# A change to a kernel

A Trainium2 kernel in Tile. Each change is traced through the code before it is run; then its result is given, and at the end why.

## The inputs

From the reference program:

~~~python
D_MODEL = 1024
BATCH = 1
SEQ = 1024
DEPTH = 1
D_MIX = D_MODEL
D_HYENA = D_MIX // 2
D_ATTN = D_MIX - D_HYENA
HEAD_DIM = 64
N_Q_HEADS = D_ATTN // HEAD_DIM
N_KV_HEADS = N_Q_HEADS // 4
GQA_GROUP = N_Q_HEADS // N_KV_HEADS
WINDOW = 128
BLOCK = 128
ROPE_THETA = 10000.0
HYENA_ORDER = 2
SHORT_CONV = 3
FILTER_EMB = 33
FILTER_HIDDEN = 64
N_DIRS = 2
DECAY_TARGET = 1e-2
FAST_DECAY_PCT = 0.3
SLOW_DECAY_PCT = 1.5
EPS = 1e-6
N_HY_PROJ = (HYENA_ORDER + 1) * D_HYENA
D_KV = N_KV_HEADS * HEAD_DIM
D_IN = N_HY_PROJ + D_HYENA + D_ATTN + 2 * D_KV + D_ATTN
kernel_name = "hymba_hyena_swa_hybrid_encoder"
F32 = jnp.float32
_drawn_inputs = setup_inputs
def setup_inputs(seed: int = 0) -> dict:
    key = jax.random.key(seed)
    ks = jax.random.split(key, 24)
    nrm = lambda k, shape, s: jax.random.normal(k, shape, F32) * s
    return {
        'x': nrm(ks[0], (BATCH, SEQ, D_MODEL), 1.0),
        'norm_g': 1.0 + nrm(ks[1], (DEPTH, D_MODEL), 0.02),
        'w_in': nrm(ks[2], (DEPTH, D_MODEL, D_IN), D_MODEL ** -0.5),
        'conv_w': nrm(ks[3], (DEPTH, SHORT_CONV, N_HY_PROJ), SHORT_CONV ** -0.5),
        'conv_b': nrm(ks[4], (DEPTH, N_HY_PROJ), 0.01),
        'filt_w1': nrm(ks[5], (DEPTH, FILTER_EMB, FILTER_HIDDEN), FILTER_EMB ** -0.5),
        'filt_b1': nrm(ks[6], (DEPTH, FILTER_HIDDEN), 0.1),
        'filt_w2': nrm(ks[7], (DEPTH, FILTER_HIDDEN, FILTER_HIDDEN), FILTER_HIDDEN ** -0.5),
        'filt_b2': nrm(ks[8], (DEPTH, FILTER_HIDDEN), 0.1),
        'filt_w3': nrm(ks[9], (DEPTH, FILTER_HIDDEN, FILTER_HIDDEN), FILTER_HIDDEN ** -0.5),
        'filt_b3': nrm(ks[10], (DEPTH, FILTER_HIDDEN), 0.1),
        'filt_w4': nrm(ks[11], (DEPTH, FILTER_HIDDEN, HYENA_ORDER * N_DIRS * D_HYENA), FILTER_HIDDEN ** -0.5),
        'filt_sin_freq': 1.0 + nrm(ks[12], (DEPTH, FILTER_HIDDEN), 0.02),
        'hyena_bias': nrm(ks[13], (DEPTH, HYENA_ORDER, D_HYENA), 1.0),
        'q_norm_g': 1.0 + nrm(ks[14], (DEPTH, HEAD_DIM), 0.02),
        'k_norm_g': 1.0 + nrm(ks[15], (DEPTH, HEAD_DIM), 0.02),
        'attn_sink': nrm(ks[16], (DEPTH, N_Q_HEADS), 0.5),
        'hy_out_norm_g': 1.0 + nrm(ks[17], (DEPTH, D_HYENA), 0.02),
        'attn_out_norm_g': 1.0 + nrm(ks[18], (DEPTH, D_ATTN), 0.02),
        'w_out': nrm(ks[19], (DEPTH, D_MIX, D_MODEL), D_MIX ** -0.5),
    }
def setup_inputs(seed=0):
    import zlib
    import numpy as np
    out = dict(_drawn_inputs(seed))
    spreads = {}
    factors = {'filt_sin_freq': 4.912,
     'q_norm_g': 8.0,
     'k_norm_g': 8.0,
     'attn_sink': 8.0,
     'hy_out_norm_g': 35.867,
     'attn_out_norm_g': 34.316,
     'conv_b': 4.243}
    for name, (base, spread) in spreads.items():
        noise = np.random.default_rng([zlib.crc32(name.encode()), seed]).standard_normal(out[name].shape)
        drawn = base * np.exp(spread * noise) if base else spread * noise
        out[name] = __import__('jax').numpy.asarray(drawn.astype(out[name].dtype))
    for name, factor in factors.items():
        out[name] = (out[name] * factor).astype(out[name].dtype)
    return out
~~~

## The kernel

This version passes the check below.

~~~python
import math
from contextlib import ExitStack
import numpy as np
import concourse.bass as bass
import concourse.tile as tile
from concourse import mybir
F32 = mybir.dt.float32
F32R = mybir.dt.float32r
BF16 = mybir.dt.bfloat16
I32 = mybir.dt.int32
AF = mybir.ActivationFunctionType
ALU = mybir.AluOpType
AX = mybir.AxisListType
PSUM = bass.MemoryType.PSUM
DRAM = bass.MemoryType.DRAM
P = 128
S = 1024
DM = 1024
R8 = 8
CH = 128
NEG = -1.0e30
EPS = 1e-6
NG, NF, NM, NT = 3, 3, 2, 1
PREP, LAG = 1, 10
XL, WR, SHARE0 = 2, 2, 6
SHARE = (1.1, 1.1, 1.1, 1.1)
RT = math.sqrt(0.5)
TWO_PI_A = 6.28125
TWO_PI_B = 2.0 * math.pi - 6.28125
MAGIC = 12582912.0
def view(ap, off, dims):
    return bass.AP(
        tensor=ap.tensor, offset=ap.offset + off, ap=[list(ap.ap[0])] + [list(d) for d in dims]
    )
class Kernel:
    def __init__(self, tc, a, out, dbg=None):
        self.tc, self.nc, self.a, self.out = tc, tc.nc, a, out
        self.dbg = dbg or {}
        self.n = 0
    def dump(self, name, ap):
        if name in self.dbg:
            self.nc.sync.dma_start(self.dbg[name], ap)
    def nm(self, s):
        self.n += 1
        return f"{s}_{self.n}"
    def rsqrt(self, pool, ssq, n, inv_n, steps=None):
        nc = self.nc
        v = pool.tile([P, n], F32, tag=f"rsv{n}", name=self.nm("rsv"))
        vh = pool.tile([P, n], F32, tag=f"rsh{n}", name=self.nm("rsh"))
        t = pool.tile([P, n], F32, tag=f"rst{n}", name=self.nm("rst"))
        y = pool.tile([P, n], F32, tag=f"rsy{n}", name=self.nm("rsy"))
        V = nc.vector
        ops = [
            lambda: V.tensor_scalar(out=v, in0=ssq, scalar1=inv_n, scalar2=EPS, op0=ALU.mult, op1=ALU.add),
            lambda: V.tensor_scalar(
                out=vh, in0=ssq, scalar1=-0.5 * inv_n, scalar2=-0.5 * EPS, op0=ALU.mult, op1=ALU.add
            ),
            lambda: V.tensor_scalar(
                out=y.bitcast(I32), in0=v.bitcast(I32), scalar1=-0.5, scalar2=float(0x5F3759DF),
                op0=ALU.mult, op1=ALU.add,
            ),
        ]
        if n == 1:
            newton = [lambda: V.tensor_scalar(out=t, in0=y, scalar1=y, scalar2=vh, op0=ALU.mult, op1=ALU.mult)]
        else:
            newton = [
                lambda: V.tensor_tensor(out=t, in0=y, in1=y, op=ALU.mult),
                lambda: V.tensor_tensor(out=t, in0=t, in1=vh, op=ALU.mult),
            ]
        newton.append(lambda: V.scalar_tensor_tensor(out=y, in0=t, scalar=1.5, in1=y, op0=ALU.add, op1=ALU.mult))
        ops += 3 * newton
        if steps is None:
            for f in ops:
                f()
        else:
            steps += ops
        return y
    def constants(self, cp):
        nc, a = self.nc, self.a
        self.ident = cp.tile([P, P], F32, name="ident")
        nc.sync.dma_start(self.ident, a["ident"])
        self.identr = cp.tile([P, P], F32R, name="identr")
        nc.scalar.copy(self.identr, self.ident)
        self.identb = cp.tile([P, P], BF16, name="identb")
        nc.scalar.copy(self.identb, self.ident)
        self.conv_w = cp.tile([P, 12, 3], F32, name="conv_w")
        nc.sync.dma_start(self.conv_w, a["conv_w"])
        self.conv_b = cp.tile([P, 12], F32, name="conv_b")
        nc.sync.dma_start(self.conv_b, a["conv_b"])
        self.gn = cp.tile([P, 8], F32, name="gn")
        nc.sync.dma_start(self.gn, a["out_g"])
        self.gx = cp.tile([P, 8], F32, name="gx")
        nc.scalar.dma_start(self.gx, a["norm_g"])
        self.ones = cp.tile([P, P], F32, name="ones")
        nc.vector.memset(self.ones, 1.0)
        self.zssq = cp.tile([P, 4, 8], F32, name="zssq")
    def load_x(self, xp):
        self.xt = []
        for h in range(2):
            xt = xp.tile([P, 8, 512], F32, tag="x", name=self.nm("x"), bufs=2)
            for k in range(0, 8, 2):
                self.nc.sync.dma_start(xt[:, k : k + 2], self.a["x_t"][h][:, k : k + 2])
            self.xt.append(xt)
    def prepare_x(self, h, xp, ps):
        nc = self.nc
        V = nc.vector
        xt = self.xt[h]
        acc = xp.tile([P, 512], F32, tag="xa", name=self.nm("xa"))
        for k in range(8):
            sq = xp.tile([P, 512], F32, tag="xsq", name=self.nm("xsq"), bufs=3)
            if k == 0:
                nc.scalar.activation(acc, xt[:, k], AF.Square)
            else:
                nc.scalar.activation(sq, xt[:, k], AF.Square)
                V.tensor_tensor(out=acc, in0=acc, in1=sq, op=ALU.add)
        pt = ps.tile([P, 4, 2], F32, tag="g", name=self.nm("xss"))
        for t in range(4):
            nc.tensor.matmul(
                pt[:, t, 0:1], acc[:, t * P : (t + 1) * P], self.ones[:, 0:1], start=True, stop=True
            )
        rstd = self.rsqrt(xp, pt[:, :, 0:1].rearrange("p a b -> p (a b)"), 4, 1.0 / DM)
        row = ps.tile([P, 512], F32, tag="g", name=self.nm("xr"))
        for t in range(4):
            dg = xp.tile([P, P], F32, tag="dg", name=self.nm("dg"), bufs=2)
            V.tensor_scalar(out=dg, in0=self.ident, scalar1=rstd[:, t : t + 1], scalar2=None, op0=ALU.mult)
            nc.tensor.matmul(row[:, t * P : (t + 1) * P], self.ones, dg, start=True, stop=True)
        sl = slice(512 * h, 512 * h + 512)
        for k in range(8):
            V.scalar_tensor_tensor(
                out=xt[:, k], in0=xt[:, k], scalar=self.gx[:, k : k + 1], in1=row, op0=ALU.mult, op1=ALU.mult
            )
            hi = self.h_hi[:, k, sl]
            nc.scalar.copy(hi, xt[:, k])
            e = nc.gpsimd if k % XL == XL - 1 else V
            e.tensor_tensor(out=self.h_lo[:, k, sl], in0=xt[:, k], in1=hi.bitcast(F32), op=ALU.subtract)
    def project(self, ct, evac):
        nc = self.nc
        raw = self.wp.tile([P, 8, P], F32, tag="wraw", name=self.nm("wraw"))
        nc.sync.dma_start(raw, self.a["w_in"][ct])
        hi = self.wp.tile([P, 8, P], F32R, tag="whi", name=self.nm("whi"))
        lo = self.wp.tile([P, 8, P], F32R, tag="wlo", name=self.nm("wlo"))
        nc.scalar.copy(hi, raw)
        self.wlo_engine.tensor_tensor(out=lo, in0=raw, in1=hi.bitcast(F32), op=ALU.subtract)
        for h in range(2):
            pt = self.pj.tile([P, 512], F32, tag="proj", name=self.nm("proj"))
            sl = slice(512 * h, 512 * h + 512)
            for k in range(8):
                nc.tensor.matmul(pt, hi[:, k], self.h_hi[:, k, sl], start=k == 0, stop=False)
                nc.tensor.matmul(pt, hi[:, k], self.h_lo[:, k, sl], start=False, stop=False)
                nc.tensor.matmul(pt, lo[:, k], self.h_hi[:, k, sl], start=False, stop=k == 7)
            evac(h, pt)
            yield 5.2
    def hyena_tile(self, n, s, sp, ps):
        nc = self.nc
        ct = 4 * n + s
        raw = sp.tile([P, S], F32, tag="raw", name=self.nm("hraw"))
        sc = sp.tile([P, S], F32, tag="sc", name=self.nm("hsc"))
        def evac(h, pt):
            nc.scalar.copy(raw[:, 512 * h : 512 * h + 512], pt)
        yield from self.project(ct, evac)
        w = self.conv_w
        nc.gpsimd.tensor_scalar(
            out=sc, in0=raw, scalar1=w[:, ct, 1:2], scalar2=self.conv_b[:, ct : ct + 1],
            op0=ALU.mult, op1=ALU.add,
        )
        for o, i, j in ((slice(1, S), slice(0, S - 1), 0), (slice(0, S - 1), slice(1, S), 2)):
            nc.vector.scalar_tensor_tensor(
                out=sc[:, o], in0=raw[:, i], scalar=w[:, ct, j : j + 1], in1=sc[:, o],
                op0=ALU.mult, op1=ALU.add,
            )
        taps = sc.rearrange("p (b a) -> p a b", a=8)
        u = raw.rearrange("p (a c) -> p a c", a=8)
        for h in range(2):
            pt = ps.tile([P, 4, P], F32, tag="g", name=self.nm("uT"))
            for k in range(4):
                t = 4 * h + k
                nc.tensor.transpose(pt[:, k, :], taps[:, t], self.ident)
            nc.scalar.copy(u[:, 4 * h : 4 * h + 4, :], pt)
        nc.sync.dma_start(self.hy[n, s], u)
    def gate_tile(self, c, sp):
        nc = self.nc
        raw = sp.tile([P, S], F32, tag="raw", name=self.nm("graw"))
        def evac(h, pt):
            nc.scalar.activation(raw[:, 512 * h : 512 * h + 512], pt, AF.Silu)
        yield from self.project((12 if c < 4 else 18) + c, evac)
        nc.scalar.mul(raw, raw, self.gn[:, c : c + 1])
        nc.sync.dma_start(self.gt[:, c], raw)
    def rope_table(self, qk, ap):
        nc, a = self.nc, self.a
        gq = ap.tile([P, 2, 64], F32, tag="gq", name=self.nm("gq"), bufs=2)
        nc.scalar.dma_start(gq, a["qk_g"][qk].partition_broadcast(P))
        tab = ap.tile([P, 2, 8, 64], F32, tag="tab", name=self.nm("tab"), bufs=2)
        nc.scalar.dma_start(tab, a["rope"])
        for cs in range(2):
            nc.vector.tensor_tensor(
                out=tab[:, cs], in0=tab[:, cs], in1=view(gq[:, cs], 0, [[0, 8], [1, 64]]), op=ALU.mult
            )
        return tab
    def pair_weights(self, p, ap):
        nc = self.nc
        hi = ap.tile([P, 2, 8, P], F32R, tag="phi", name=self.nm("phi"))
        lo = ap.tile([P, 2, 8, P], F32R, tag="plo", name=self.nm("plo"))
        for c in range(2):
            raw = self.wp.tile([P, 8, P], F32, tag="wraw", name=self.nm("praw"))
            nc.sync.dma_start(raw, self.a["w_in"][16 + 2 * p + c])
            nc.scalar.copy(hi[:, c], raw)
            self.wlo_engine.tensor_tensor(out=lo[:, c], in0=raw, in1=hi[:, c].bitcast(F32), op=ALU.subtract)
        return hi, lo
    def qkv_half(self, p, w, tab, half, sp, ap):
        nc = self.nc
        V = nc.vector
        hi, lo = w
        raw = sp.tile([P, S], F32, tag="raw", name=self.nm("qraw"))
        for n in range(2):
            pt = self.pj.tile([P, 2, 2, P], F32, tag="proj", name=self.nm("qkv"))
            for b in range(2):
                j = 4 * half + 2 * n + b
                tok = slice(j * P, (j + 1) * P)
                for k in range(8):
                    hh, hl = self.h_hi[:, k, tok], self.h_lo[:, k, tok]
                    nc.tensor.matmul(pt[:, b], hh, hi[:, :, k], start=k == 0, stop=False)
                    nc.tensor.matmul(pt[:, b], hh, lo[:, :, k], start=False, stop=False)
                    nc.tensor.matmul(pt[:, b], hl, hi[:, :, k], start=False, stop=k == 7)
            nc.scalar.copy(raw[:, 512 * n : 512 * n + 512], pt.rearrange("p a b c -> p (a b c)"))
            yield 5.2
        nh = 4 if p < 2 else 2
        x = raw.rearrange("p (j h d) -> p j h d", j=4, h=4)[:, :, 0:nh]
        m = sp.tile([P, S], F32, tag="sc", name=self.nm("qm"))
        m = view(m, 0, [[nh * 64, 4], [64, nh], [1, 64]])
        nc.scalar.activation(m, x, AF.Square)
        ssq = ap.tile([P, 4 * nh], F32, tag=f"qssq{nh}", name=self.nm("qssq"))
        V.tensor_reduce(out=ssq, in_=view(m, 0, [[64, 4 * nh], [1, 64]]), axis=AX.X, op=ALU.add)
        r = self.rsqrt(ap, ssq, 4 * nh, 1.0 / 64)
        if p < 2:
            V.tensor_scalar(out=r, in0=r, scalar1=0.125, scalar2=None, op0=ALU.mult)
        V.tensor_tensor(out=x, in0=x, in1=view(r[:], 0, [[nh, 4], [1, nh], [0, 64]]), op=ALU.mult)
        tab = tab[:, :, 4 * half : 4 * half + 4]
        for d in range(2):
            V.tensor_tensor(
                out=m[:, :, :, 32 * d : 32 * d + 32], in0=x[:, :, :, 32 - 32 * d : 64 - 32 * d],
                in1=view(tab[:, 1], 32 * d, [[64, 4], [0, nh], [1, 32]]), op=ALU.mult,
            )
        V.tensor_tensor(out=x, in0=x, in1=view(tab[:, 0], 0, [[64, 4], [0, nh], [1, 64]]), op=ALU.mult)
        V.tensor_tensor(out=x, in0=x, in1=m, op=ALU.add)
        dst = self.qd[4 * half : 4 * half + 4, :, 256 * p : 256 * p + 256].rearrange("j r c -> r j c")
        nc.sync.dma_start(dst, raw.rearrange("p (j c) -> p j c", j=4))
        yield 0.0
    def filter_mlp(self, mp, keep, ps):
        nc, a = self.nc, self.a
        zT = mp.tile([66, 512], F32, name="zT")
        nc.scalar.dma_start(zT, a["zT"])
        w1 = mp.tile([66, P], F32, name="w1")
        w23 = mp.tile([P, 2, P], F32, name="w23")
        nc.vector.memset(w1, 0.0)
        nc.vector.memset(w23, 0.0)
        fb = mp.tile([P, 4], F32, name="fb")
        for h in range(2):
            r = slice(64 * h, 64 * h + 64)
            nc.scalar.dma_start(w1[33 * h : 33 * h + 33, r], a["filt_w1"])
            nc.scalar.dma_start(w23[r, 0, r], a["filt_w2"])
            nc.scalar.dma_start(w23[r, 1, r], a["filt_w3"])
            nc.scalar.dma_start(fb[r, :], a["filt_b"])
        V = nc.vector
        h = None
        for l in range(3):
            pt = ps.tile([P, 512], F32, tag="g", name=self.nm("mlp"))
            if l == 0:
                nc.tensor.matmul(pt, w1, zT, start=True, stop=True)
            else:
                nc.tensor.matmul(pt, w23[:, l - 1, :], h, start=True, stop=True)
            y = mp.tile([P, 512], F32, tag="my", name=self.nm("my"))
            k = mp.tile([P, 512], F32, tag="mk", name=self.nm("mk"))
            V.tensor_scalar(
                out=y, in0=pt, scalar1=fb[:, l : l + 1], scalar2=fb[:, 3:4], op0=ALU.add, op1=ALU.mult
            )
            V.tensor_scalar(
                out=k, in0=y, scalar1=1.0 / (2.0 * math.pi), scalar2=MAGIC, op0=ALU.mult, op1=ALU.add
            )
            V.tensor_scalar(out=k, in0=k, scalar1=-MAGIC, scalar2=None, op0=ALU.add)
            V.scalar_tensor_tensor(out=y, in0=k, scalar=-TWO_PI_A, in1=y, op0=ALU.mult, op1=ALU.add)
            V.scalar_tensor_tensor(out=y, in0=k, scalar=-TWO_PI_B, in1=y, op0=ALU.mult, op1=ALU.add)
            V.tensor_scalar(
                out=y, in0=y, scalar1=3.1415925, scalar2=-3.1415925, op0=ALU.min, op1=ALU.max
            )
            h = mp.tile([P, 512], F32, tag="mh", name=self.nm("mh"), bufs=2)
            nc.scalar.activation(h, y, AF.Sin)
        hh = keep.tile([P, S], F32R, name="hh")
        hl = keep.tile([64, S], F32R, name="hl")
        self.hh, self.hl = hh, hl
        for n in range(2):
            cols, src = slice(512 * n, 512 * n + 512), h[64 * n : 64 * n + 64]
            for k in range(2):
                nc.scalar.copy(hh[64 * k : 64 * k + 64, cols], src)
            own = hh[64 * n : 64 * n + 64, cols]
            V.tensor_tensor(out=hl[:, cols], in0=src, in1=own.bitcast(F32), op=ALU.subtract)
        self.h3 = h
    def filter_weights(self, mp, keep, ps):
        nc, a = self.nc, self.a
        V = nc.vector
        h = self.h3
        w4 = mp.tile([64, 2, 2, 4, CH], F32, name="w4")
        nc.scalar.dma_start(w4, a["filt_w4"].rearrange("h (o d s c) -> h o d s c", o=2, d=2, s=4))
        wd = mp.tile([64, 2, 4, 2, CH], F32, name="wd")
        for o in range(2):
            for d, op in ((0, ALU.add), (1, ALU.subtract)):
                V.tensor_tensor(out=wd[:, o, :, d, :], in0=w4[:, o, 0], in1=w4[:, o, 1], op=op)
        self.wf = keep.tile([P, 2, 4, 2, CH], F32R, name="wf")
        nc.scalar.copy(self.wf[0:64], wd)
        V.tensor_tensor(out=self.wf[64:128], in0=wd, in1=self.wf[0:64].bitcast(F32), op=ALU.subtract)
        self.e0 = keep.tile([33, 512], F32, name="e0")
        hb = mp.tile([1, 2, 512], F32, name="hb")
        nc.scalar.dma_start(hb, a["hyena_bias"])
        for o in range(2):
            pt = ps.tile([1, 512], F32, tag="g", name=self.nm("e0p"))
            nc.tensor.matmul(pt, h[0:64, 0:1], w4[0:64, o, 0].rearrange("p s c -> p (s c)"), start=True, stop=True)
            V.tensor_tensor(out=self.e0[32 * o : 32 * o + 1], in0=pt, in1=hb[:, o], op=ALU.add)
    def filter_spectrum(self, o, s, fp, ps):
        nc = self.nc
        V = nc.vector
        ADD, SUB = ALU.add, ALU.subtract
        dec = fp.tile([P, 8, CH], F32, tag="dec", name=self.nm("dec"), bufs=1)
        nc.sync.dma_start(dec, self.a["decay"][s])
        eo = fp.tile([P, 8, 2, CH], F32, tag="eo", name=self.nm("eo"), bufs=1)
        wf = self.wf[:, o, s].rearrange("p e c -> p (e c)")
        for t in range(0, 8, 2):
            pt = ps.tile([P, 2, 2, CH], F32, tag="f", name=self.nm("gen"))
            for k in range(2):
                pf = pt[:, k].rearrange("p e c -> p (e c)")
                cols = slice((t + k) * P, (t + k + 1) * P)
                nc.tensor.matmul(pf, self.hh[:, cols], wf, start=True, stop=False)
                nc.tensor.matmul(pf, self.hl[:, cols], wf[0:64], start=False, stop=True)
            V.tensor_tensor(
                out=eo[:, t : t + 2], in0=pt, in1=view(dec[:, t], 0, [[CH, 2], [0, 2], [1, CH]]), op=ALU.mult
            )
            yield 1.1
        V.tensor_copy(eo[0:1, 0, 0, :], self.e0[32 * o : 32 * o + 1, s * CH : (s + 1) * CH])
        pos, neg = self.d, self.dn
        def dft(out, terms):
            for n, (m, t, e) in enumerate(terms):
                nc.tensor.matmul(out, m, eo[:, t, e], start=n == 0, stop=n == len(terms) - 1)
        def x_part(out, t):
            if t in (0, 4):
                dft(out[:, 0], [(pos[:, t, 0], t, 0)])
                dft(out[:, 1], [(pos[:, t, 1], t, 1)])
            else:
                dft(out[:, 0], [(pos[:, t, 0], t, 0), (pos[:, 8 - t, 0], 8 - t, 0)])
                dft(out[:, 1], [(pos[:, t, 1], t, 1), (pos[:, 8 - t, 1], 8 - t, 1)])
        def y_part(out, t):
            dft(out[:, 0], [(pos[:, t, 1], t, 0), (neg[:, 2 + t, :], 8 - t, 0)])
            dft(out[:, 1], [(neg[:, t - 1, :], t, 1), (pos[:, 8 - t, 0], 8 - t, 1)])
        def bank(a, b):
            pt = ps.tile([P, 2, 2, CH], F32, tag="f", name=self.nm("dft"))
            for k, (f, t) in enumerate((a, b)):
                f(pt[:, k], t)
            return pt
        def tmp(tag, n=2):
            return fp.tile([P, n, 2, CH], F32, tag=tag, name=self.nm(tag), bufs=1)
        def copied(pt):
            t = fp.tile([P, 2, 2, CH], F32, tag="c0", name=self.nm("fc"), bufs=2)
            nc.scalar.copy(t, pt)
            return t
        def tt(out, x, y, op):
            V.tensor_tensor(out=out, in0=x, in1=y, op=op)
        kt = fp.tile([P, 8, 2, CH], F32, tag="kt", name=self.nm("kt"), bufs=1)
        def two(q, r):
            return view(kt[:], q * 2 * CH, [[(r - q) * 2 * CH, 2], [1, 2 * CH]])
        flat = [[1, 2 * CH]]
        tq = tmp("t")
        x04 = copied(bank((x_part, 0), (x_part, 4)))
        tt(tq[:, 0], x04[:, 0], x04[:, 1], ADD)
        tt(tq[:, 1], x04[:, 0], x04[:, 1], SUB)
        xy2 = bank((x_part, 2), (y_part, 2))
        gh = fp.tile([P, 2, 2, 2, CH], F32, tag="b4", name=self.nm("gh"))
        tt(gh[:, 0], tq, xy2, ADD)
        tt(gh[:, 1], tq, xy2, SUB)
        yield 2.4
        xy1 = copied(bank((x_part, 1), (y_part, 1)))
        xy3 = bank((x_part, 3), (y_part, 3))
        uv = fp.tile([P, 2, 2, 2, CH], F32, tag="b4", name=self.nm("uv"))
        tt(uv[:, 0], xy1, xy3, ADD)
        tt(uv[:, 1], xy1, xy3, SUB)
        yield 1.4
        W = 2 * CH
        g01 = view(gh[:], 0, [[2 * W, 2]] + flat)
        h01 = view(gh[:], W, [[2 * W, 2]] + flat)
        uv0 = view(uv[:], 0, [[3 * W, 2]] + flat)
        tt(two(0, 2), g01, uv0, ADD)
        tt(two(4, 6), g01, uv0, SUB)
        uw = tmp("t")
        tt(uw[:, 0], uv[:, 1, 0], uv[:, 0, 1], ADD)
        tt(uw[:, 1], uv[:, 1, 0], uv[:, 0, 1], SUB)
        uwf = view(uw[:], 0, [[W, 2]] + flat)
        for q, r, c in ((1, 7, RT), (5, 3, -RT)):
            V.scalar_tensor_tensor(out=two(q, r), in0=uwf, scalar=c, in1=h01, op0=ALU.mult, op1=ADD)
        yield 3.2
        return kt
    def butterfly(self, s, d, out, inverse, bp):
        V = self.nc.vector
        ADD, SUB = ALU.add, ALU.subtract
        ef = bp.tile([P, 2, 2, 2, CH], F32, tag="b4", name=self.nm("ef"))
        ml = bp.tile([P, 2, 2, 2, CH], F32, tag="b4", name=self.nm("ml"))
        V.tensor_tensor(out=ef[:, 0], in0=s[:, 0:2], in1=s[:, 2:4], op=ADD)
        V.tensor_tensor(out=ef[:, 1], in0=s[:, 0:2], in1=s[:, 2:4], op=SUB)
        V.tensor_tensor(out=ml[:, 0], in0=d[:, 0:2], in1=d[:, 2:4, ::-1], op=ADD)
        V.tensor_tensor(out=ml[:, 1], in0=d[:, 0:2], in1=d[:, 2:4, ::-1], op=SUB)
        def dst(q0, c0, q1, c1):
            if inverse:
                q0, q1 = (8 - q0) % 8, (8 - q1) % 8
            o0, o1 = (2 * q0 + c0) * CH, (2 * q1 + c1) * CH
            return view(out[:], o0, [[o1 - o0, 2], [1, CH]])
        e0, f0, e1, f1 = ef[:, 0, 0], ef[:, 0, 1], ef[:, 1, 0], ef[:, 1, 1]
        ap_, mp_, am, mm = ml[:, 0, 0], ml[:, 0, 1], ml[:, 1, 0], ml[:, 1, 1]
        V.tensor_tensor(out=dst(0, 0, 0, 1), in0=e0, in1=f0, op=ADD)
        V.tensor_tensor(out=dst(4, 0, 4, 1), in0=e0, in1=f0, op=SUB)
        V.tensor_tensor(out=dst(2, 0, 6, 1), in0=e1, in1=f1[:, ::-1], op=ADD)
        V.tensor_tensor(out=dst(6, 0, 2, 1), in0=e1, in1=f1[:, ::-1], op=SUB)
        gp = bp.tile([P, 2, CH], F32, tag="gp", name=self.nm("gp"), bufs=1)
        gm = bp.tile([P, 2, CH], F32, tag="gm", name=self.nm("gm"), bufs=1)
        V.tensor_tensor(out=gp, in0=mp_, in1=mm[:, ::-1], op=ADD)
        V.tensor_tensor(out=gm, in0=mm, in1=mp_[:, ::-1], op=SUB)
        for o, c, x, y in (
            (dst(1, 0, 7, 1), RT, gp, ap_),
            (dst(5, 0, 3, 1), -RT, gp, ap_),
            (dst(7, 0, 1, 1), RT, gm, am),
            (dst(3, 0, 5, 1), -RT, gm, am),
        ):
            V.scalar_tensor_tensor(out=o, in0=x, scalar=c, in1=y, op0=ALU.mult, op1=ADD)
    def long_conv(self, kt, u, gate, out, bp, ps):
        nc = self.nc
        V = nc.vector
        ADD, SUB, MUL = ALU.add, ALU.subtract, ALU.mult
        def dft(t):
            pt = ps.tile([P, 2, 2, CH], F32, tag="f", name=self.nm("fw"))
            for k in range(2):
                for c in range(2):
                    nc.tensor.matmul(pt[:, k, c], self.d[:, t + k, c], u[:, t + k], start=True, stop=True)
            return pt
        sm = bp.tile([P, 4, 2, CH], F32, tag="b4", name=self.nm("sm"))
        df = bp.tile([P, 4, 2, CH], F32, tag="b4", name=self.nm("df"))
        for t in (0, 2):
            p0 = dft(t)
            c0 = bp.tile([P, 2, 2, CH], F32, tag="c0", name=self.nm("c0"), bufs=2)
            nc.scalar.copy(c0, p0)
            p4 = dft(t + 4)
            V.tensor_tensor(out=sm[:, t : t + 2], in0=c0, in1=p4, op=ADD)
            V.tensor_tensor(out=df[:, t : t + 2], in0=c0, in1=p4, op=SUB)
            yield 1.3
        x = bp.tile([P, 8, 2, CH], F32, tag="x", name=self.nm("X"))
        self.butterfly(sm, df, x, False, bp)
        yield 5.5
        y = bp.tile([P, 8, 2, CH], F32, tag="eo", name=self.nm("Y"), bufs=1)
        def spread(c):
            return view(kt[:], c * CH, [[2 * CH, 8], [0, 2], [1, CH]])
        V.tensor_tensor(out=y, in0=x, in1=spread(1), op=MUL)
        V.tensor_tensor(out=x, in0=x, in1=spread(0), op=MUL)
        yield 4.4
        V.tensor_tensor(out=x[:, :, 0], in0=x[:, :, 0], in1=y[:, :, 1], op=SUB)
        V.tensor_tensor(out=x[:, :, 1], in0=x[:, :, 1], in1=y[:, :, 0], op=ADD)
        sm = bp.tile([P, 4, 2, CH], F32, tag="b4", name=self.nm("ism"))
        df = bp.tile([P, 4, 2, CH], F32, tag="b4", name=self.nm("idf"))
        V.tensor_tensor(out=sm, in0=x[:, 0:4], in1=x[:, 4:8], op=ADD)
        V.tensor_tensor(out=df, in0=x[:, 0:4], in1=x[:, 4:8], op=SUB)
        yield 4.4
        v = bp.tile([P, 8, 2, CH], F32, tag="x", name=self.nm("V"))
        self.butterfly(sm, df, v, True, bp)
        yield 5.5
        for t in (0, 4):
            pt = ps.tile([P, 4, CH], F32, tag="f", name=self.nm("inv"))
            for k in range(4):
                for c in range(2):
                    nc.tensor.matmul(pt[:, k], self.di[:, t + k, c], v[:, t + k, c], start=c == 0, stop=c == 1)
            V.tensor_tensor(out=out[:, t : t + 4], in0=pt, in1=gate[:, t : t + 4], op=MUL)
            yield 0.6
    def hyena_quarter(self, s, bp, ps):
        nc = self.nc
        kt = self.kt
        def rows(tag, bufs):
            return bp.tile([P, 8, CH], F32, tag=tag, name=self.nm(tag), bufs=bufs)
        u, g1, g2 = rows("u", 2), rows("g", 2), rows("g", 2)
        for n, t in enumerate((u, g1, g2)):
            nc.sync.dma_start(t, self.hy[n, s])
        z = rows("u", 2)
        yield from self.long_conv(kt, u, g1, z, bp, ps)
        kt = yield from self.filter_spectrum(1, s, bp, ps)
        z2 = rows("u", 2)
        yield from self.long_conv(kt, z, g2, z2, bp, ps)
        for t in range(8):
            sq = bp.tile([P, 2, CH], F32, tag="gp", name=self.nm("zsq"), bufs=1)[:, 0]
            nc.scalar.activation(sq, z2[:, t], AF.Square, accum_out=self.zssq[:, s, t : t + 1])
        nc.sync.dma_start(self.zd[s], z2)
        if s < 3:
            self.kt = yield from self.filter_spectrum(0, s + 1, bp, ps)
    def attention_setup(self, ap):
        nc, a = self.nc, self.a
        V = nc.vector
        self.mask3 = ap.tile([P, 3, P], F32, name="mask3", bufs=1)
        nc.scalar.dma_start(self.mask3, a["mask_max"])
        mt = ap.tile([P, 3, P], F32, tag="mj", name="mt", bufs=1)
        nc.scalar.dma_start(mt[:, 0:2], a["mask_t"])
        self.mtb = ap.tile([P, 2, P], BF16, name="mtb", bufs=1)
        nc.scalar.copy(self.mtb, mt[:, 0:2])
        self.sink = ap.tile([P, 8], F32, name="sink", bufs=1)
        nc.scalar.dma_start(self.sink, a["attn_sink"].partition_broadcast(P))
        one = ap.tile([P, 2], F32, name="one", bufs=1)
        V.memset(one[:, 0:1], 1.0)
        V.memset(one[:, 1:2], 0.0)
        self.one = one
        self.kt1 = ap.tile([P, 2, S], F32R, name="kt1", bufs=1)
        self.kt2 = ap.tile([66, 2, S], F32R, name="kt2", bufs=1)
        self.vv = ap.tile([P, 8, 2, 66], F32, name="vv", bufs=1)
        nc.scalar.copy(self.vv[:, :, :, 64:66], view(one[:], 0, [[0, 16], [1, 2]]).rearrange("p (a b) c -> p a b c", a=8))
    def block_operands(self, j, ap, ps):
        nc = self.nc
        V = nc.vector
        raw = ap.tile([P, 12, 64], F32, tag="qkv", name=self.nm("qkv"))
        nc.sync.dma_start(raw.rearrange("p h d -> p (h d)"), self.qd[j])
        qq = ap.tile([P, 8, 130], F32R, tag="qq", name=self.nm("qq"), bufs=2)
        nc.scalar.copy(qq[:, :, 64:128], raw[:, 0:8])
        V.tensor_tensor(out=qq[:, :, 0:64], in0=raw[:, 0:8], in1=qq[:, :, 64:128].bitcast(F32), op=ALU.subtract)
        nc.scalar.copy(qq[:, :, 129:130], self.mask3[:, 1, 0:8].rearrange("p (a b) -> p a b", b=1))
        kk = ap.tile([P, 2, 194], F32R, tag="kk", name=self.nm("kk"), bufs=1)
        nc.scalar.copy(
            view(kk[:], 0, [[194, 2], [64, 2], [1, 64]]), view(raw[:, 8:10], 0, [[64, 2], [0, 2], [1, 64]])
        )
        V.tensor_tensor(out=kk[:, :, 128:192], in0=raw[:, 8:10], in1=kk[:, :, 0:64].bitcast(F32), op=ALU.subtract)
        nc.scalar.copy(kk[:, :, 192:194], view(self.one[:], 0, [[0, 2], [1, 2]]))
        nc.scalar.copy(self.vv[:, j, :, 0:64], raw[:, 10:12])
        for lo, n_, dst in ((0, P, self.kt1), (P, 66, self.kt2)):
            pt = ps.tile([P, 2, P], F32R, tag="m", name=self.nm("kT"))
            for g in range(2):
                nc.tensor.transpose(pt[0:n_, g], kk[:, g, lo : lo + n_], self.identr)
            nc.scalar.copy(dst[0:n_, :, j * P : (j + 1) * P], pt[0:n_].bitcast(F32))
        return qq
    def attention_max(self, j, qq, ap, ps):
        nc = self.nc
        V = nc.vector
        k0, k1 = max(j - 1, 0), min(j + 1, 7)
        nk = k1 - k0 + 1
        mask = self.mask3[:, 1 - (j - k0) : 1 - (j - k0) + nk]
        mx = ap.tile([P, 8], F32, tag="mx", name=self.nm("mx"))
        qa, qb = [], []
        for g in range(2):
            pt = ps.tile([P, 4, P], F32R, tag="m", name=self.nm("aT"))
            for h in range(4):
                nc.tensor.transpose(pt[:, h], qq[:, 4 * g + h, 0:128], self.identr)
            at = ap.tile([P, 4, P], F32R, tag="qa", name=self.nm("qa"), bufs=4)
            nc.scalar.copy(at, pt.bitcast(F32))
            qa.append(at)
        for g in range(2):
            for h in range(4):
                pm = ps.tile([P, 3, P], F32, tag="m", name=self.nm("smax"))
                nc.tensor.matmul(
                    pm[:, 0:nk].rearrange("p a b -> p (a b)"), qa[g][:, h],
                    self.kt1[:, g, k0 * P : (k1 + 1) * P], start=True, stop=True,
                )
                junk = ap.tile([P, 3, P], F32, tag="mj", name=self.nm("mj"), bufs=1)
                V.tensor_tensor_reduce(
                    out=junk[:, 0:nk], in0=pm[:, 0:nk], in1=mask, op0=ALU.add, op1=ALU.max,
                    scale=1.0, scalar=NEG, accum_out=mx[:, 4 * g + h : 4 * g + h + 1],
                )
        V.tensor_tensor(out=mx, in0=mx, in1=self.sink, op=ALU.max)
        negm = qq[:, :, 128:129].rearrange("p a b -> p (a b)")
        V.tensor_scalar(out=negm, in0=mx, scalar1=-1.0, scalar2=None, op0=ALU.mult)
        es = ap.tile([P, 8], F32, tag="es", name=self.nm("es"))
        V.tensor_tensor(out=es, in0=self.sink, in1=negm.bitcast(F32), op=ALU.add)
        nc.scalar.activation(es, es, AF.Exp)
        for g in range(2):
            pt = ps.tile([P, 4, P], F32R, tag="m", name=self.nm("bT"))
            for h in range(4):
                nc.tensor.transpose(pt[0:66, h], qq[:, 4 * g + h, 64:130], self.identr)
            bt = ap.tile([66, 4, P], F32R, tag="qb", name=self.nm("qb"), bufs=4)
            nc.scalar.copy(bt, pt[0:66].bitcast(F32))
            qb.append(bt)
        o = ap.tile([P, 8, 64], F32, tag="ao", name=self.nm("ao"), bufs=3)
        return j, k0, nk, qa, qb, es, o
    def attention_scores(self, blk, g, hp, ap, ps):
        nc = self.nc
        j, k0, nk, qa, qb, es, o = blk
        st = ps.tile([P, 4, 2 * P], F32, tag="st", name=self.nm("st"))
        av = qa[g][:, 2 * hp : 2 * hp + 2].rearrange("p a b -> p (a b)")
        bv = qb[g][:, 2 * hp : 2 * hp + 2].rearrange("p a b -> p (a b)")
        for n in range(nk):
            kb = k0 + n
            edge = 0 if kb < j else (1 if kb > j else None)
            keys = slice(kb * P, (kb + 1) * P)
            nc.tensor.matmul(st[:, n], self.kt1[:, g, keys], av, start=True, stop=False)
            nc.tensor.matmul(st[:, n], self.kt2[:, g, keys], bv, start=False, stop=edge is None)
            if edge is not None:
                nc.tensor.matmul(
                    st[:, n].rearrange("p (a b) -> p a b", a=2), self.identb,
                    view(self.mtb[:, edge], 0, [[0, 2], [1, P]]), start=False, stop=True,
                )
        pf = ap.tile([P, 3, 2 * P], F32, tag="pf", name=self.nm("pf"), bufs=3)
        nc.scalar.activation(pf[:, 0:nk], st[:, 0:nk], AF.Exp)
        return pf
    def attention_values(self, blk, g, hp, probs, ap, ps):
        nc = self.nc
        V = nc.vector
        j, k0, nk, qa, qb, es, o = blk
        pv = ps.tile([P, 2, 66], F32, tag="pv", name=self.nm("pv"))
        for h in range(2):
            for n in range(nk):
                cols = slice(h * P, (h + 1) * P)
                nc.tensor.matmul(pv[:, h], probs[:, n, cols], self.vv[:, k0 + n, g], start=n == 0, stop=n == nk - 1)
        h0 = 4 * g + 2 * hp
        den = ap.tile([P, 2], F32, tag="den", name=self.nm("den"))
        V.tensor_tensor(out=den, in0=pv[:, :, 64:65].rearrange("p a b -> p (a b)"), in1=es[:, h0 : h0 + 2], op=ALU.add)
        V.reciprocal(den, den)
        V.tensor_tensor(
            out=o[:, h0 : h0 + 2], in0=pv[:, :, 0:64], in1=view(den[:], 0, [[1, 2], [0, 64]]), op=ALU.mult
        )
    def attention_norm(self, blk, ap):
        nc = self.nc
        of = blk[-1].rearrange("p h d -> p (h d)")
        sq = ap.tile([P, 512], F32, tag="mj", name=self.nm("osq"), bufs=1)
        ssq = ap.tile([P, 1], F32, tag="ossq", name=self.nm("ossq"))
        nc.scalar.activation(sq, of, AF.Square, accum_out=ssq)
        rstd = self.rsqrt(ap, ssq, 1, 1.0 / 512)
        nc.scalar.mul(of, of, rstd[:, 0:1])
        nc.sync.dma_start(self.od[blk[0]], of)
    def output_weights(self, c, op, sp):
        nc = self.nc
        raw = sp.tile([P, DM], F32, tag="wraw", name=self.nm("woraw"))
        nc.sync.dma_start(raw, self.a["w_out"][c * P : (c + 1) * P])
        nc.scalar.copy(self.woh[:, c], raw)
        nc.gpsimd.tensor_tensor(out=self.wol[:, c], in0=raw, in1=self.woh[:, c].bitcast(F32), op=ALU.subtract)
    def hyena_output(self, c, rstd, sp, ps):
        nc = self.nc
        V = nc.vector
        g = sp.tile([P, S], F32, tag="gate", name=self.nm("gate"))
        nc.sync.dma_start(g, self.gt[:, c])
        y = sp.tile([P, 8, P], F32, tag="y", name=self.nm("y"))
        nc.sync.dma_start(y, self.zd[c])
        for t in range(8):
            nc.scalar.mul(y[:, t], y[:, t], rstd[:, t : t + 1])
        for h in range(2):
            pt = ps.tile([P, 4, P], F32, tag="t", name=self.nm("yT"))
            for k in range(4):
                nc.tensor.transpose(pt[:, k], y[:, 4 * h + k], self.ident)
            gv = g.rearrange("p (b a) -> p a b", a=8)[:, 4 * h : 4 * h + 4]
            V.tensor_tensor(out=gv, in0=pt, in1=gv, op=ALU.mult)
        nc.scalar.copy(self.yh[:, c], g)
        V.tensor_tensor(out=self.yl[:, c], in0=g, in1=self.yh[:, c].bitcast(F32), op=ALU.subtract)
    def output_operands(self, j, op, ps):
        nc, a = self.nc, self.a
        V = nc.vector
        rows = slice(j * P, (j + 1) * P)
        xt = op.tile([P, DM], F32, tag="xr", name=self.nm("xr"))
        nc.sync.dma_start(xt, a["x"][rows])
        g = op.tile([P, 4, P], F32, tag="ga", name=self.nm("ga"))
        nc.sync.dma_start(g, self.gt[:, 4:8, rows])
        of = op.tile([P, 512], F32, tag="of", name=self.nm("of"))
        nc.sync.dma_start(of, self.od[j])
        pt = ps.tile([P, 4, P], F32, tag="t", name=self.nm("oT"))
        for c in range(4):
            nc.tensor.transpose(pt[:, c], of[:, c * P : (c + 1) * P], self.ident)
        V.tensor_tensor(out=g, in0=pt, in1=g, op=ALU.mult)
        ah = op.tile([P, 4, P], F32R, tag="ah", name=self.nm("ah"))
        al = op.tile([P, 4, P], F32R, tag="al", name=self.nm("al"))
        nc.scalar.copy(ah, g)
        V.tensor_tensor(out=al, in0=g, in1=ah.bitcast(F32), op=ALU.subtract)
        return j, xt, ah, al
    def output_part(self, blk, n, c0, po):
        nc = self.nc
        j, xt, ah, al = blk
        rows = slice(j * P, (j + 1) * P)
        cols = slice(512 * n, 512 * n + 512)
        for c in range(c0, c0 + 4):
            yh, yl = (self.yh[:, c, rows], self.yl[:, c, rows]) if c < 4 else (ah[:, c - 4], al[:, c - 4])
            nc.tensor.matmul(po, yh, self.woh[:, c, cols], start=c == 0, stop=False)
            nc.tensor.matmul(po, yh, self.wol[:, c, cols], start=False, stop=False)
            nc.tensor.matmul(po, yl, self.woh[:, c, cols], start=False, stop=c == 7)
        if c0 == 4:
            nc.vector.tensor_tensor(out=xt[:, cols], in0=po, in1=xt[:, cols], op=ALU.add)
            nc.sync.dma_start(self.out[rows, cols], xt[:, cols])
    def run(self):
        tc, nc, a = self.tc, self.nc, self.a
        with ExitStack() as top:
            def pool(stack, name, bufs, **kw):
                return stack.enter_context(tc.tile_pool(name=name, bufs=bufs, reuse_waits="tile", **kw))
            def banks(stack, name, side="left", **tags):
                p = tc.tile_pool(name=name, bufs=1, space=PSUM, reuse_waits="tile", side=side)
                return Banks(stack.enter_context(p), tags)
            dp = top.enter_context(tc.tile_pool(name="scratch", bufs=1, space=DRAM))
            self.gt = dp.tile([P, 8, S], F32, name="gt")
            self.qd = dp.tile([8, P, 768], F32, name="qd")
            self.zd = [dp.tile([P, 8, CH], F32, name=f"zd{s}") for s in range(4)]
            self.hy = {
                (n, s): dp.tile([P, 8, CH], F32, name=f"hy{n}{s}") for n in range(3) for s in range(4)
            }
            self.od = [dp.tile([P, 512], F32, name=f"od{j}") for j in range(8)]
            cp = pool(top, "const", 1)
            self.constants(cp)
            left, right, psum = ExitStack(), ExitStack(), ExitStack()
            hp = pool(left, "hT", 1)
            self.h_hi = hp.tile([P, 8, S], F32R, name="h_hi")
            self.h_lo = hp.tile([P, 8, S], F32R, name="h_lo")
            sp = Defaults(pool(left, "stage", 1), raw=2, sc=1)
            self.wp = Defaults(pool(left, "w", 2), whi=2, wlo=2, wraw=WR)
            self.wlo_engine = nc.gpsimd
            self.pj = pool(psum, "pj", 2, space=PSUM)
            psr = ExitStack()
            pg = banks(psum, "psG", g=NG)
            pf = banks(psr, "psF", side="right", f=NF)
            ps = Both(pg, pf)
            keep = pool(right, "mlpk", 1, side="right")
            qs = ExitStack()
            qp = pool(qs, "qkv", 1)
            def run_all(*gens):
                for g in gens:
                    for _ in g:
                        pass
            def chain(*gens):
                for g in gens:
                    yield from g
            def weave(a, b, share, whole=True):
                ta = tb = 0.0
                while a is not None or b is not None:
                    if a is None and not whole:
                        return
                    if b is None or (a is not None and ta * share <= tb):
                        try:
                            ta += next(a)
                        except StopIteration:
                            a = None
                    else:
                        try:
                            tb += next(b)
                        except StopIteration:
                            b = None
            H = [[self.hyena_tile(n, s, sp, ps) for n in range(3)] for s in range(4)]
            G = [self.gate_tile(c, sp) for c in range(8)]
            with ExitStack() as px:
                mp = pool(px, "mlp", 1, side="right")
                with ExitStack() as py:
                    xp = pool(py, "x", 1, side="right")
                    self.load_x(xp)
                    self.prepare_x(0, xp, ps)
                    w = self.pair_weights(2, qp)
                    tab_k = self.rope_table(1, qp)
                    self.prepare_x(1, xp, ps)
                    self.filter_mlp(mp, keep, ps)
                self.filter_weights(pool(px, "w4", 1, side="right"), keep, ps)
            tab_q = self.rope_table(0, qp)
            dpool = pool(right, "dft", 1, side="right")
            self.d = dpool.tile([P, 8, 2, P], F32, name="d")
            self.dn = dpool.tile([P, 6, P], F32, name="dn")
            self.di = dpool.tile([P, 8, 2, P], F32, name="di")
            nc.scalar.dma_start(self.d, a["dft"])
            nc.scalar.dma_start(self.dn, a["dft_neg"])
            nc.scalar.dma_start(self.di, a["dft_inv"])
            cpool = Defaults(pool(right, "spectrum", 1, side="right"), b4=4)
            def first():
                yield from chain(*(self.qkv_half(2, w, tab_k, h, sp, qp) for h in range(2)))
                yield from H[0][0]
                for p in range(2):
                    v = self.pair_weights(p, qp)
                    yield from chain(*(self.qkv_half(p, v, tab_q, h, sp, qp) for h in range(2)))
                    yield from H[0][1 + p]
            def spectrum():
                self.kt = yield from self.filter_spectrum(0, 0, cpool, ps)
            weave(spectrum(), first(), SHARE0)
            qs.close()
            bp = Split(cpool, Defaults(pool(right, "conv", 1, side="right"), x=1), ("x", "u", "g", "gp", "gm"))
            fill = [H[1] + G[0:3], H[2] + G[3:6], H[3] + G[6:8]]
            for s in range(3):
                weave(self.hyena_quarter(s, bp, ps), chain(*fill[s]), SHARE[s])
            left.close()
            psum.close()
            ap = pool(top, "attn", 2)
            pa = banks(top, "psA", st=1, m=NM, pv=1)
            def attention():
                self.attention_setup(ap)
                qq = {j: self.block_operands(j, ap, pa) for j in range(2)}
                yield 1.0
                blk = {0: self.attention_max(0, qq.pop(0), ap, pa)}
                yield 1.0
                units = [(j, g, hp) for j in range(8) for g in range(2) for hp in range(2)]
                probs = {0: self.attention_scores(blk[0], 0, 0, ap, pa)}
                for n, (j, g, hp) in enumerate(units):
                    k = n % 4
                    if k == 0 and j < 6:
                        qq[j + 2] = self.block_operands(j + 2, ap, pa)
                    if n + 1 < len(units):
                        nj, ng, nhp = units[n + 1]
                        probs[n + 1] = self.attention_scores(blk[nj], ng, nhp, ap, pa)
                    if k == 1 and j < 7:
                        blk[j + 1] = self.attention_max(j + 1, qq.pop(j + 1), ap, pa)
                    self.attention_values(blk[j], g, hp, probs.pop(n), ap, pa)
                    if k == 1 and j > 0:
                        self.attention_norm(blk.pop(j - 1), ap)
                    yield 3.0
                self.attention_norm(blk.pop(7), ap)
                yield 0.0
            att = attention()
            weave(self.hyena_quarter(3, bp, ps), att, SHARE[3], whole=False)
            right.close()
            psr.close()
            ps = banks(top, "psB", side="right", o=2, t=NT)
            op = pool(top, "out", 1, side="right")
            self.woh = op.tile([P, 8, DM], F32R, name="woh")
            self.wol = op.tile([P, 8, DM], F32R, name="wol")
            self.yh = op.tile([P, 4, S], F32R, name="yh")
            self.yl = op.tile([P, 4, S], F32R, name="yl")
            bp = pool(top, "blockO", 2, side="right")
            xp = pool(top, "hy_out", 1, side="right")
            def preparation():
                ztot = xp.tile([P, 8], F32, name="ztot")
                nc.vector.tensor_reduce(
                    out=ztot, in_=self.zssq.rearrange("p s t -> p t s"), axis=AX.X, op=ALU.add
                )
                rstd = self.rsqrt(xp, ztot, 8, 1.0 / 512)
                for c in range(8):
                    self.output_weights(c, op, xp)
                    if c < 4:
                        self.hyena_output(c, rstd, xp, ps)
                    yield
            def output_block(j):
                ready = self.output_operands(j, bp, ps)
                yield
                po = [ps.tile([P, 512], F32, tag="o", name=self.nm("po")) for _ in range(2)]
                for k in range(4):
                    self.output_part(ready, k % 2, 4 * (k // 2), po[k % 2])
                    yield
            def outputs():
                nxt = output_block(0)
                next(nxt)
                for j in range(8):
                    cur = nxt
                    for k in range(4):
                        if k == 3 and j < 7:
                            nxt = output_block(j + 1)
                            next(nxt)
                        next(cur)
                        yield
            prep, outs = preparation(), outputs()
            n = 0
            for _ in att:
                for _ in range(PREP):
                    next(prep, None)
                if n >= LAG:
                    next(outs)
                n += 1
            for _ in outs:
                pass
class Defaults:
    def __init__(self, pool, **tags):
        self.pool, self.tags = pool, tags
    def tile(self, shape, dtype, tag, name, bufs=None):
        return self.pool.tile(shape, dtype, tag=tag, name=name, bufs=self.tags.get(tag, bufs or 1))
class Split:
    def __init__(self, first, second, tags):
        self.pools, self.tags = (first, second), tags
    def tile(self, shape, dtype, tag, name, bufs=None):
        return self.pools[tag in self.tags].tile(shape, dtype, tag=tag, name=name, bufs=bufs)
class Both:
    def __init__(self, *pools):
        self.of = {t: p for p in pools for t in p.tags}
    def tile(self, shape, dtype, tag, name):
        return self.of[tag].tile(shape, dtype, tag, name)
class Banks:
    def __init__(self, pool, tags):
        self.pool, self.tags = pool, tags
    def tile(self, shape, dtype, tag, name, bufs=None):
        return self.pool.tile(shape, dtype, tag=tag, name=name, bufs=self.tags[tag])
def shape_constants():
    f32 = np.float32
    i = np.arange(P)
    c = {"ident": np.eye(P, dtype=f32)}
    ang = 2.0 * np.pi * np.outer(8 * i[:, None] + np.arange(8), i + 0.5).reshape(P, 8, P) / 2048.0
    d = np.stack([np.cos(ang), -np.sin(ang)], axis=2)
    c["dft"] = d.astype(f32)
    c["dft_neg"] = np.concatenate([-d[:, 1:4, 0], -d[:, 5:8, 1][:, ::-1]], axis=1).astype(f32)
    c["dft_inv"] = (d / 1024.0).transpose(3, 1, 2, 0).astype(f32)
    tok = (8 * i[None, :] + np.arange(8)[:, None]).reshape(-1)
    t = np.linspace(0.0, 1.0, S, dtype=f32)
    f = np.linspace(1e-4, 15, 16, dtype=f32)
    w = (2.0 * math.pi * np.arange(S, dtype=f32) / S).astype(f32)
    fw = (f[None, :] * w[:, None]).astype(f32)
    z = np.concatenate([t[:, None], np.cos(fw), -np.sin(fw)], axis=1).astype(f32)[tok]
    c["zT"] = np.concatenate([z[:512].T, z[512:].T], axis=0)
    deltas = np.linspace(math.log(1e-2) / 1.5, math.log(1e-2) / 0.3, 512, dtype=f32)
    decay = np.exp(-t[:, None] * np.abs(deltas)[None, :]).astype(f32)
    c["decay"] = decay.reshape(P, 8, 4, CH).transpose(2, 0, 1, 3)
    pos = (128 * np.arange(8)[None, :] + i[:, None]).astype(f32)
    inv = (10000.0 ** (-np.arange(32, dtype=f32) / 32)).astype(f32)
    an = (pos[:, :, None] * inv).astype(f32)
    co, si = np.cos(an), np.sin(an)
    c["rope"] = np.stack([np.concatenate([co, co], -1), np.concatenate([-si, si], -1)], axis=1).astype(f32)
    left = np.where(i[:, None] <= i[None, :], 0.0, NEG).astype(f32)
    right = np.where(i[None, :] <= i[:, None], 0.0, NEG).astype(f32)
    c["mask_max"] = np.stack([left, np.zeros_like(left), right], axis=1)
    c["mask_t"] = np.stack([left.T, right.T], axis=1)
    return c
def laid_out(x):
    f = {}
    f["x"] = x["x"][0]
    f["x_t"] = x["x"][0].reshape(2, 512, 8, P).transpose(0, 3, 2, 1)
    f["norm_g"] = x["norm_g"][0].reshape(8, P).T
    f["w_in"] = x["w_in"][0].reshape(8, P, 26, P).transpose(2, 1, 0, 3)
    f["conv_w"] = x["conv_w"][0].reshape(3, 12, P).transpose(2, 1, 0)
    f["conv_b"] = x["conv_b"][0].reshape(12, P).T
    f["out_g"] = np.concatenate([x["hy_out_norm_g"][0], x["attn_out_norm_g"][0]]).reshape(8, P).T
    f["filt_w1"] = x["filt_w1"][0]
    f["filt_w2"] = x["filt_w2"][0]
    f["filt_w3"] = x["filt_w3"][0]
    f["filt_w4"] = x["filt_w4"][0]
    f["filt_b"] = np.stack([x["filt_b1"][0], x["filt_b2"][0], x["filt_b3"][0], x["filt_sin_freq"][0]], axis=1)
    f["hyena_bias"] = x["hyena_bias"]
    q, k = x["q_norm_g"][0], x["k_norm_g"][0]
    f["qk_g"] = np.stack([np.stack([g, np.concatenate([g[32:], g[:32]])]) for g in (q, k)])
    f["attn_sink"] = x["attn_sink"][0]
    f["w_out"] = x["w_out"][0]
    f.update(shape_constants())
    return {n: np.ascontiguousarray(v) for n, v in f.items()}
def kernel(**inputs):
    import concourse.bacc as bacc
    from concourse.bass_utils import run_bass_kernel_spmd
    arrays = laid_out({n: np.asarray(v) for n, v in inputs.items()})
    nc = bacc.Bacc("TRN2", target_bir_lowering=False, num_devices=1)
    aps, given = {}, {}
    for n, v in arrays.items():
        aps[n] = nc.dram_tensor(f"in_{n}", v.shape, mybir.dt.from_np(v.dtype), kind="ExternalInput").ap()
        given[f"in_{n}"] = v
    out = nc.dram_tensor("out_x", (S, DM), F32, kind="ExternalOutput").ap()
    with tile.TileContext(nc) as tc:
        Kernel(tc, aps, out).run()
    r = run_bass_kernel_spmd(nc, [given], core_ids=[0])
    return r.results[0]["out_x"].reshape(1, S, DM)
~~~

## The check

Each version is built for the chip and then run in the instruction-level simulator with its race detector on. The run must end, and the outputs must be finite and agree with the reference within bounds. A version can fail by a data race, a semaphore race, a deadlock, NaN or inf, wrong values, a read of memory that it has not written, or a refusal by the build. The simulator fills memory that was never written with NaN and refuses most reads of bytes that still belong to an earlier tile. Tile gives a tile its slot at its first write; tiles of one tag take their slots in the order in which the code first writes them, while other ready work may be reordered; a deadlock over slots is found when the kernel is built. The race detector takes semaphore waits and drains, with what follows from them, as order. Queue order serves between TensorE's matmuls and transposes, except in the row-tile case below; on another engine it does not order a compute instruction's write after an earlier compute instruction's read, whatever the distance. It also counts as data races, when nothing orders them, two engines on one PSUM bank and 32-partition quadrant, reads included; two matmuls from different row tiles of one tiling mode into one bank and quadrant; and two Pool instructions in which different Q7 cores both read or both write the same 16 partitions, the cores being counted from each operand's start partition. A wait on an engine's compute instruction covers its earlier compute instructions. Most reads of SBUF or PSUM bytes last written under another tensor's name are refused, padding included.

## Change 1, to the kernel above

~~~diff
--- before.py
+++ after.py
@@ -21,9 +21,9 @@
 NEG = -1.0e30
 EPS = 1e-6
 NG, NF, NM, NT = 3, 3, 2, 1
-PREP, LAG = 1, 10
+PREP, LAG = 1, 0
 XL, WR, SHARE0 = 2, 2, 6
-SHARE = (1.1, 1.1, 1.1, 1.1)
+SHARE = (1.1, 1.1, 1.1, 0.6)
 RT = math.sqrt(0.5)
 TWO_PI_A = 6.28125
 TWO_PI_B = 2.0 * math.pi - 6.28125
~~~

### Trace

1. The diff, in order.
   - `LAG` goes from 10 to 0. It is read only in the tail loop of `run`, in `if n >= LAG: next(outs)`. It sets when `output_block` work starts relative to `preparation`, so it touches `woh`, `wol`, `yh`, `yl`, `od`, and the PSUM tags `o` (2 banks) and `t` (1 bank).
   - `SHARE[3]` goes from 1.1 to 0.6. It is read only in `weave(self.hyena_quarter(3, bp, ps), att, SHARE[3], whole=False)`. It sets how many attention steps precede the tail loop. No shape, tag or pool size changes.

2. How far does attention get before the tail loop?
   - One `long_conv` yields 1.3·2 + 5.5 + 4.4 + 4.4 + 5.5 + 0.6·2 = 23.6.
   - `filter_spectrum` yields 1.1·4 + 2.4 + 1.4 + 3.2 = 11.4.
   - For s = 3 there is no trailing spectrum, so ta ends at 58.6.
   - `attention` yields 1, 1, then 32 units of 3.0, then 0.0: 35 yields in all.
   - Old share: 64.46, so tb stops at 65, which is 21 units or 23 yields, leaving 12.
   - New share: 35.16, so tb passes 35 and stops at 38, which is 12 units or 14 yields, leaving 21.

3. Do 21 remaining steps exhaust `outs` and raise StopIteration? `outputs` yields 8·4 = 32 times, and at most 21 `next(outs)` calls are made in the loop. `for _ in outs` drains the remaining 11, so this is harmless.

4. Is `od[j]` written before `output_operands(j)` reads it?
   - `attention_norm(blk.pop(j - 1), ap)` runs in unit 4j+1, so `od[j]` is written at unit 4j+5.
   - Tail step i runs unit 12+i for i up to 19. Block j's operands are read at outs step 4j−1, which sits beside unit 4j+11.
   - For j = 0 the read is at step 0, beside unit 12, and `od[0]` was written at unit 5.
   - Block 5 is read at step 19, beside unit 31, and `od[5]` was written at unit 25. Blocks 6 and 7 are read after `att` ends, and `od[7]` is written in `att`'s last step. The code order holds throughout.

5. Are the operands of `output_part` written before its first read? The first trip of the tail loop runs `att` once, then with `PREP` = 1 calls `next(prep, None)` once.
   - That call executes `ztot`, `rstd`, then c = 0: `nc.scalar.copy(self.woh[:, c], raw)`, the `wol[:, 0]` subtraction, and `hyena_output(0, ...)`, which writes `yh[:, 0]` and `yl[:, 0]`. Then it yields.
   - With n = 0 and `LAG` = 0, `next(outs)` runs in this same trip. `next(nxt)` performs `output_operands(0)`. Then j = 0, k = 0 calls `next(cur)`, which allocates `po` and calls `output_part(ready, 0, 0, po[0])`.
   - Inside, `for c in range(c0, c0 + 4)` runs c = 0, 1, 2, 3 and reads `self.yh[:, c, rows]`, `self.woh[:, c, cols]`, `wol` and `yl`.
   - At c = 1 none of `yh[:, 1]`, `yl[:, 1]`, `woh[:, 1]`, `wol[:, 1]` has any earlier write in the code. Their writes come on trip 1 (c = 1), trip 2 and trip 3.

6. Could the scheduler rescue this by waiting for the later writes? Dependencies are taken from the traced order, so a read traced before the write leaves the write waiting on the read. The matmul at c = 1 therefore runs before `woh[:, 1]` is filled. The four tiles already have slots from their c = 0 writes, so nothing defers the allocation.

7. Later trips, briefly. Outs step 2 (k = 2, c0 = 4) reads `woh[:, 4:8]` after only three preparation steps, so c = 4 to 7 are unwritten there too. In the old version the first `next(outs)` came at n = 10, after 11 calls on an 8-step `prep`, so all eight chunks existed.

8. What lies in those bytes? The `out` pool is on the right side, opened after `right.close()`, so it may lie over space of the closed `mlpk`, `dft`, `spectrum` and `conv` pools. Those bytes either still belong to an earlier tile or were never written. The simulator refuses the first and holds NaN in the second; in both cases the first event is a read of unwritten memory.

9. Do the PSUM slots deadlock? Tag `t` alternates `yT` and `oT` tiles, each consumed by VectorE before the next is needed. Tag `o` holds two tiles per block, both finished within the block's four parts. No cycle shows.

10. Weighing: the `SHARE` hunk only shifts work into the tail loop and is consistent with `od`. The `LAG` hunk makes the first `output_part` consume chunks 1 to 3 of `yh`, `yl`, `woh` and `wol` after only chunk 0 has been written. This is fixed by code order on every schedule, so the forecast is a read of memory not yet written.

Verdict before the run: it reads memory that it has not written, or goes out of bounds (chance of passing: 2 in 100).

### Result

The version read memory that it had not written, or went out of bounds.

~~~text
RuntimeError: Attempt to read data for sbuf tensor yh_4834 (id: 606) accessed memory that's potentially conflicting with
  - dn_419 (line 747, 
~~~

## Trying a fix

Steps 5 to 8 found this: `yh_4834` (id 606) is `yh`, read in chunks not yet written, over bytes of `dn_419`; the message is cut after "line 747, ". `LAG = 0` set it off. Four chunks must precede the first part, eight the third: `PREP = 4` supplies both and keeps `LAG`.

~~~diff
--- before.py
+++ after.py
@@ -22,5 +22,5 @@
 EPS = 1e-6
 NG, NF, NM, NT = 3, 3, 2, 1
-PREP, LAG = 1, 0
+PREP, LAG = 4, 0
 XL, WR, SHARE0 = 2, 2, 6
 SHARE = (1.1, 1.1, 1.1, 0.6)
~~~

Trip 0 now traces chunks 0 to 3 before parts 0 reads them, and trip 1 traces 4 to 7 before trip 2 reads them, so `yh`, `yl`, `woh` and `wol` are all covered. `od[j]` keeps its six-unit lead. Tile sizes and counts stay the same. More preparation is queued between attention units, but `wraw`, `gate`, `y` and tag `t` are consumed in code order, so a slot deadlock is only a small risk. Chance of passing: 93 in 100.

The patched version passed the check.

The run confirms that `PREP = 4` with `LAG = 0` passes; the patched version was not run on a chip. It cures the fault and gives up preparing one chunk per attention step: all eight are traced in trips 0 and 1. "`od[j]` keeps its six-unit lead" holds only for j = 1 to 5; `od[0]` leads by seven units, and blocks 6 and 7 are read after `att` ends. Neither hunk was tested alone.

## Why change 1 failed

Dependencies follow the traced order, so a write traced after a read waits for it and cannot supply it. The rule broken is the check's own: most reads of bytes still belonging to an earlier tile are refused, as this one of `yh` was. Before the change, eleven preparation calls preceded the first part.

A chip would be harmed too, by the code's order alone: the matmuls would sum stale bytes from `dn` or other old contents into the output (not run).

The trace in hindsight. The forecast before the first run was right. Step 5 decided it: after one preparation call, `output_part` at c = 1 finds no earlier write. Recounted: ta ends at 58.6; the weave stops at tb = 65 and 38, leaving 12 and 21 attention steps; `od[j]` is written at unit 4j+5 and read beside unit 4j+11 for j from 1 while `att` lasts. In step 9 the word "alternates" is loose, since each `hyena_output` writes two `yT` tiles in a row; no deadlock follows from that. Step 8 left open whether the bytes belonged to an earlier tile or were never written; the message settles the former for `yh`. The second exposure in step 7, `woh[:, 4:8]` at outs step 2, is absent from the patched version, where all eight chunks are traced by the end of trip 1.

To carry over. When a change alters the pace or the delay between a producer generator and its consumer generator, count the producer calls made before each consumer step and compare them with the calls needed to fill the chunks that step reads, here four at the first part and eight at the first with `c0` = 4.
